# A change to a kernel

A Trainium2 kernel in raw Bass. Each change is traced through the code before it is run; then its result is given, and at the end why.

## The inputs

From the reference program:

~~~python
D_MODEL = 1024
BATCH = 1
SEQ = 256
DEPTH = 2
D_FF = 2816
EPS = 1e-6
NSA_HEADS = 8
NSA_KV_GROUPS = 2
HEAD_DIM = 64
NSA_WIDTH = NSA_HEADS * HEAD_DIM
KV_WIDTH = NSA_KV_GROUPS * HEAD_DIM
CMP_BLOCK = 32
CMP_STRIDE = 16
CMP_HIDDEN = 128
SLC_BLOCK = 64
RATIO = SLC_BLOCK // CMP_STRIDE
SLC_TOP_N = 16
WINDOW = 512
Q_BLOCK = 128
FORCE_BONUS = 1e4
CONV_WIDTH = 512
CONV_K = 3
IN_SIZES = (NSA_WIDTH, 3 * NSA_HEADS, KV_WIDTH, KV_WIDTH, KV_WIDTH, KV_WIDTH,
            KV_WIDTH, KV_WIDTH, CONV_WIDTH, CONV_WIDTH, CONV_WIDTH)
IN_COLS = sum(IN_SIZES)
IN_SPLITS = tuple(int(s) for s in np.cumsum(IN_SIZES)[:-1])
MIX_OUT = NSA_WIDTH + CONV_WIDTH
RWKV_HEAD = 64
RWKV_HEADS = D_MODEL // RWKV_HEAD
DECAY_LORA = 64
AAA_LORA = 64
GATE_LORA = 128
LNX_EPS = 64e-5
DEPTH_2 = 1
MEM_LEN = 256
SSD_HEADS = 16
SSD_HEAD_DIM = 64
SSD_INNER = SSD_HEADS * SSD_HEAD_DIM
SSD_GROUPS = 4
SSD_STATE = 128
SSD_CONV = 4
SSD_CHUNK = 128
ATT_HEADS = 16
ATT_HEAD_DIM = 64
KV_RANK = 256
def setup_inputs(seed=0):
    out = dict(first_inputs(seed))
    for name, value in second_inputs(seed + 1).items():
        if name != "x":
            out[name + "_2"] = value
    for name, value in third_inputs(seed + 2).items():
        if name != "x":
            out[name + "_3"] = value
    return out
def setup_inputs(seed=0):
    import zlib
    import numpy as np
    out = dict(_drawn_inputs(seed))
    spreads = {}
    factors = {'gla_b_gate_3': 3.42, 'gla_norm_3': 35.028, 'kv_norm_3': 23.006, 'swa_sinks_3': 64.0}
    for name, (base, spread) in spreads.items():
        noise = np.random.default_rng([zlib.crc32(name.encode()), seed]).standard_normal(out[name].shape)
        drawn = base * np.exp(spread * noise) if base else spread * noise
        out[name] = __import__('jax').numpy.asarray(drawn.astype(out[name].dtype))
    for name, factor in factors.items():
        out[name] = (out[name] * factor).astype(out[name].dtype)
    return out
~~~

## The kernel

This version passes the check below. Parts that the changes do not touch are left out, as marked.

~~~python
import itertools
from contextlib import ExitStack
import numpy as np
import concourse.bass as bass
from concourse import mybir
P = 128
D = 1024
FF = 2816
NF = FF // P
T1 = 256
T3 = 272
NPAR = 2
SLOT = 2048
NRAW = 8
NHI = 5
UNIT = 1024
# ... lines 17 to 22 left out
AX_X = mybir.AxisListType.X
FFNS = ("l0_ffn1", "l0_ffn2", "l1_ffn1", "l1_ffn2")
def table(sizes):
    at, out = 0, {}
# ... lines 27 to 30 left out
COLS, NCOL = table(
# ... lines 32 to 34 left out
    + [(f"ln{i}_{s}_2", 8) for i in range(1, 5) for s in "gb"]
    + [("conv_w_2", 64), ("conv_b_2", 16), ("d_skip_2c", 8), ("ssd_norm_w_2", 8), ("kv_norm_w_2", 2)]
    + [("norm_gains_3", 96), ("kv_norm_3", 8), ("gla_b_gate_3", 4), ("gla_norm_3", 2)])
ROWS, NROW = table([("dt_bias_2", 16), ("a_log_2", 16), ("d_skip_2", 16), ("swa_sinks_3", 16)])
# ... lines 39 to 45 stand in the diff
    def put(name, a):
        at, n = CSTS[name]
        a = np.asarray(a, np.float32)
        c[:a.shape[0], at:at + n] = a.reshape(a.shape[0], -1)
# ... lines 50 to 68 left out
    put("nlow", -low[0])
    put("nup", -up.astype(np.float32))
    put("id64", ih == jh)
    put("mask64", np.concatenate([ih < jh, ih <= jh], 1))
# ... lines 73 to 80 stand in the diff
    cos, sin, turn = np.ones((P, T3), np.float32), np.zeros((P, T3), np.float32), np.zeros((P, P), np.float32)
    for h in (0, 64):
        for x in (0, 8):
            cos[h + x:h + x + 8] = np.cos(ang)
# ... lines 85 to 93 left out
def bc(ap, *shape):
    full = list(ap.shape) + list(shape)
    for _ in shape:
        ap = ap.unsqueeze(len(ap.shape))
    return ap.broadcast_to(full)
def bc_mid(ap, n):
    return ap.unsqueeze(1).broadcast_to([ap.shape[0], n] + list(ap.shape[1:]))
class Sig:
    def __init__(self, h, b, n):
        self.h, self.b, self.n = h, b, n
# ... lines 104 to 106 left out
class Line:
    def __init__(self, e, own):
        self.e, self.own, self.n, self.top = e, own, 0, {}
    def wait_ge(self, h, v):
        if self.top.get(id(h), 0) < v:
            self.top[id(h)] = v
            self.e.wait_ge(h, v)
    def mark(self, inst):
        inst.then_inc(self.own, 1)
        self.n += 1
    def turn(self):
        self.wait_ge(self.own, self.n)
    def tt(self, o, a, b, op):
        return self.e.tensor_tensor(o, a, b, op)
    def ts(self, o, a, s1, s2, op0, op1=None):
        if s2 is None:
            return self.e.tensor_scalar(o, a, s1, None, op0)
        return self.e.tensor_scalar(o, a, s1, s2, op0, op1)
    def stt(self, o, a, s, b, op0, op1):
        return self.e.scalar_tensor_tensor(o, a, s, b, op0, op1)
    def cp(self, o, a):
        return self.e.tensor_copy(o, a)
    def red(self, o, a, op):
        return self.e.tensor_reduce(o, a, AX_X, op)
    def act(self, o, a, f, **kw):
        return self.e.activation(o, a, f, **kw)
    def mm(self, o, a, b, first=True, final=True, loose=False):
        return self.e.matmul(o, a, b, start=first, stop=final, skip_group_check=loose)
    def mm3(self, o, a, b, first=True, final=True, loose=False):
# ... lines 136 to 138 left out
    def tr(self, o, a, ident):
        return self.e.transpose(o, a, ident)
def p3(ap, k):
    return ap.rearrange("p (k t) -> p k t", k=k)
class Weights:
    def __init__(self, K):
        self.K, self.units = K, []
        self.raw, at = K.place("raw", NRAW * UNIT)
        self.lo_ = K.alias("lo", at, NRAW * UNIT)
        self.hi_, _ = K.place("hi", NHI * UNIT, F32R)
        self.landed = [K.sem(f"raw{i}") for i in range(NRAW)]
        self.cvh, self.cvl, self.cvp, self.done = [K.sem(n) for n in ("cvh", "cvl", "cvp", "wdone")]
        self.at_act = self.at_dve = self.at_pool = self.nring = 0
        self.his, self.before, self.last = [], [], {}
    def add(self, *aps, spare=None, at=()):
        first, at = len(self.units), list(at)
# ... lines 155 to 177 left out
    def hi(self, act, upto):
        for w in range(self.at_act, min(upto, len(self.units))):
# ... lines 180 to 183 left out
            act.act(self.views(w)[0], self.raw[:, r:r + UNIT], ACT.Copy).then_inc(self.cvh, 1)
# ... lines 185 to 188 left out
        hi, lo = self.views(w)
        return e.tt(lo, self.raw[:, r:r + UNIT], hi.bitcast(F32), ALU.subtract)
    def lo(self, dve, upto):
        for w in range(self.at_dve, min(upto, len(self.units))):
            if w % 3 != 2:
                self.low(dve, w).then_inc(self.cvl, 1)
            self.at_dve = w + 1
    def lo_pool(self, pool, upto):
        for w in range(self.at_pool, min(upto, len(self.units))):
            if w % 3 == 2:
                self.low(pool, w).then_inc(self.cvp, 1)
            self.at_pool = w + 1
# ... lines 201 to 205 left out
    def used(self, w):
        return self.done, w + 1
class K:
    def __init__(self, nc, ctx, d, out):
        self.nc, self.ctx, self.d, self.out = nc, ctx, d, out
        self.sems, self.count, self.owns, self.nown = {}, {}, [], 0
        self.mem = self.hybrid = None
        self.at = (nc.sbuf_base + 63) // 64 * 64
        self.W = Weights(self)
        self.par, _ = self.place("par", NPAR * SLOT)
        self.cst, self.cols, self.rows = [self.place(n, w)[0] for n, w in
                                          (("cst", NCST), ("cols", NCOL + P), ("rows", NROW))]
        self.xT = p3(self.place("xT", 8 * T3)[0][:, :], 8)
        h, at = self.place("hT_hi", 8 * T3)
        self.Hf, self.H = p3(h[:, :], 8), p3(self.alias("hh", at, 8 * T3)[:, :], 8)
        l, at = self.place("hT_lo", 8 * T3)
        self.Lf, self.L = p3(l[:, :], 8), p3(self.alias("hl", at, 8 * T3)[:, :], 8)
        self.HL = (self.H, self.L)
        self.yT = p3(self.place("yT", 8 * T3)[0][:, :], 8)
        self.sq_, at = self.place("sq", 8 * T3)
# ... lines 226 to 235 stand in the diff
        self.at += (4 * n + 63) // 64 * 64
        return self.nc.alloc_sbuf_tensor_at(name, [P, n], dt, offset=at), at
    def alias(self, name, at, n, dt=F32R):
        return self.nc.alloc_sbuf_tensor_at(name, [P, n], dt, offset=at)
    def over(self, name, start, k, T):
        return p3(self.alias(name, self.Aat + 4 * start, k * T)[:, :], k)
    def carve(self, start=0):
        pos = self.pos = [start]
# ... lines 244 to 252 left out
    def sem(self, name):
        if name not in self.sems:
            self.sems[name] = self.ctx.enter_context(self.nc.semaphore("s_" + name))
        return self.sems[name]
    def sig(self, name, n):
        b = self.count.get(name, 0)
        self.count[name] = b + n
        return Sig(self.sem(name), b, n)
# ... lines 261 to 267 left out
    def c(self, name, j=None, w=128):
        at, n = CSTS[name]
        if j is None:
            return self.cst[:, at:at + n]
        return self.cst[:, at + j * w:at + (j + 1) * w]
    def col(self, name, j):
        at = COLS[name][0] + j
        return self.cols[:, at:at + 1]
    def row(self, name):
        at, n = ROWS[name]
        return self.rows[:, at:at + n]
def tiles(T):
    return ((0, 0, P), (1, P, P)) + (((2, T1, T3 - T1),) if T == T3 else ())
class Enter:
    def __init__(self, K):
        self.K = K
        self.xl = [K.sem(f"xload{i}") for i in range(4)]
        self.cg, self.cl, self.c2 = K.sem("cgain"), K.sem("cload"), K.sem("cload2")
        self.asked = False
    def sp(self, sp):
        K, W = self.K, self.K.W
# ... lines 289 to 299 left out
    def loaded(self):
        return self.cl, 32
    def all(self, e):
        e.wait_ge(*self.gains())
        e.wait_ge(*self.loaded())
    def tables(self, pool):
        K, late = self.K, self.asked
# ... lines 307 to 321 left out
class Store:
    def __init__(self, K, prev):
        self.K, self.prev, self.ol = K, prev, K.sem("out")
    def pe(self, pe):
        pass
    def act(self, act):
        for k in range(8):
            self.prev.upd_act(act, k)
    def dve(self, dve):
        for k in range(8):
            self.prev.upd_dve(dve, k)
    def pool(self, pool):
        self.prev.upd_pool(pool)
# ... lines 335 to 339 left out
class Norm:
    def __init__(self, K, T, mult, add, bank, sq=None):
        self.K, self.T, self.mult, self.add, self.bank = K, T, mult, add, bank
        self.sq = K.sq if sq is None else sq
        self.sum, self.var, self.rs, self.spr = [K.sig(n, 1) for n in ("nsum", "nvar", "nrs", "nspr")]
        self.r = K.small[:, 300:303]
        self.parts = [(P, 0, 2)] + ([(16, 2, 3)] if T == T3 else [])
        self.out = K.ps[bank + 1][:, 0:T]
    def sums(self, pe, parts, first=True, final=True):
        K, ps = self.K, self.K.ps[self.bank]
# ... lines 350 to 358 left out
        ps = self.K.ps[self.bank]
# ... lines 360 to 371 left out
    def power(self, pool):
        half = self.K.c("half")
        pool.wait_ge(*self.var(0))
        for n, a, b in self.parts:
            t = pool.tt(self.r[0:n, a:b], self.r[0:n, a:b], half[0:n, :].broadcast_to([n, b - a]), ALU.pow)
        t.then_inc(self.rs.h, 1)
    def spread(self, pe):
        K = self.K
        pe.wait_ge(*self.rs(0))
        for m, c, n in tiles(self.T):
            t = pe.mm(self.out[:, c:c + n], self.r[0:n, m:m + 1].broadcast_to([n, P]), K.ident[0:n, 0:n])
        t.then_inc(self.spr.h, 1)
class RmsExit:
    BANK = 6
    def __init__(self, K, T, down, gain, j, half, over=None, sq=None):
        self.K, self.T, self.down, self.over = K, T, down, over
        self.sq = K.sq if sq is None else sq
        self.gain = lambda k: K.col(gain, j * 8 + k)
        f = 4.0 if half else 1.0
        self.norm = Norm(K, T, f / D, f * 1e-6, self.BANK, self.sq)
        self.y, self.ysq, self.pr, self.xu = [K.sig(*a) for a in (("y", 8), ("ysq", 8), ("pair", 3), ("xu", 8))]
        down.early = self.early
# ... lines 394 to 399 left out
    def pe(self, pe):
        self.norm.sums(pe, [(4, self.pr(2)), (6, self.ysq(6)), (7, self.ysq(7))], False, True)
        self.norm.spread(pe)
    def act(self, act):
        K, T = self.K, self.T
# ... lines 405 to 410 left out
        K, T = self.K, self.T
# ... lines 412 to 421 left out
    def pool(self, pool):
        self.K.W.lo_pool(pool, self.down.upto(4))
        self.norm.power(pool)
        self.K.W.lo_pool(pool, self.down.upto(5))
# ... lines 426 to 430 left out
        K, T = self.K, self.T
# ... lines 432 to 438 left out
class LayerExit:
    def __init__(self, K, T, down, n, half):
        self.K, self.T, self.down, self.n = K, T, down, n
        self.f = 2.0 if half else 1.0
        self.norm = Norm(K, T, 1.0 / D, self.f * self.f * 1e-5, 6)
        self.y, self.mn, self.yc, self.ysq, self.pr = [
            K.sig(*a) for a in (("y", 8), ("mean", 1), ("yc", 8), ("ysq", 8), ("pair", 3))]
# ... lines 446 to 448 left out
        K, T = self.K, self.T
# ... lines 450 to 456 left out
    def pe(self, pe):
        self.means(pe)
        self.norm.sums(pe, self.squares())
        self.norm.spread(pe)
    def act(self, act):
        K, T = self.K, self.T
        K.W.hi(act, self.down.upto(5))
        for k in range(8):
            act.wait_ge(*self.yc(k))
            act.act(K.sq[:, k, 0:T], K.yT[:, k, 0:T], ACT.Square).then_inc(self.ysq.h, 1)
    def dve(self, dve):
        K, T = self.K, self.T
        for n in range(8):
            dve.wait_ge(*self.down.bank(n))
# ... lines 471 to 474 left out
        dve.wait_ge(*self.mn(0))
        dve.wait_ge(*self.y(7))
        for k in range(8):
            y = K.yT[:, k, 0:T]
            dve.stt(y, self.mean[:, 0:T], -1.0 / D, y, ALU.mult, ALU.add).then_inc(self.yc.h, 1)
            if k in (3, 5, 7):
                i = k - 3
                dve.wait_ge(*self.ysq(i + 1))
                dve.tt(K.sq[:, i, 0:T], K.sq[:, i, 0:T], K.sq[:, i + 1, 0:T], ALU.add).then_inc(self.pr.h, 1)
        self.norm.variance(dve)
    def pool(self, pool):
        self.K.W.lo_pool(pool, self.down.upto(5))
        self.norm.power(pool)
    def x(self, k):
        return self.xa(k)
    def upd_act(self, act, k):
        K, T = self.K, self.T
        act.wait_ge(*self.yn(k))
        act.act(K.xT[:, k, 0:T], K.yT[:, k, 0:T], ACT.Identity,
                bias=K.col(f"ln{self.n}_b_2", k)).then_inc(self.xa.h, 1)
    def upd_dve(self, dve, k):
        K, T = self.K, self.T
        dve.wait_ge(*self.norm.spr(0))
        y = K.yT[:, k, 0:T]
        dve.stt(y, y, K.col(f"ln{self.n}_g_2", k), self.norm.out, ALU.mult, ALU.mult).then_inc(self.yn.h, 1)
# ... lines 500 to 510 stand in the diff
    def act(self, act):
        K, T = self.K, self.T
        if self.start:
            act.wait_ge(*K.enter.gains())
# ... lines 515 to 527 left out
    def high(self, act, k):
        act.wait_ge(*self.prev.x(k))
        act.act(self.K.H[:, k, 0:self.T], self.K.xT[:, k, 0:self.T], ACT.Copy, scale=self.gain(k)).then_inc(self.hh.h, 1)
    def square(self, act, k):
        act.act(self.K.sq[:, k, 0:self.T], self.K.xT[:, k, 0:self.T], ACT.Square).then_inc(self.sq.h, 1)
    def dve(self, dve):
        K, T = self.K, self.T
        if self.start:
            dve.wait_ge(*K.enter.gains())
        self.prev.upd_dve(dve, 0)
        for k in range(8):
# ... lines 539 to 541 left out
            dve.wait_ge(*self.hh(k))
            dve.stt(K.L[:, k, 0:T], K.xT[:, k, 0:T], self.gain(k), K.H[:, k, 0:T].bitcast(F32),
                    ALU.mult, ALU.subtract).then_inc(self.hl.h, 1)
# ... lines 545 to 547 left out
        for k in (0, 2, 4, 6):
            dve.wait_ge(*self.sq(k + 1))
            dve.tt(K.sq[:, k, 0:T], K.sq[:, k, 0:T], K.sq[:, k + 1, 0:T], ALU.add).then_inc(self.pr.h, 1)
        self.norm.variance(dve, then=(self.var, self.after))
    def pool(self, pool):
        self.prev.upd_pool(pool)
    def scale(self, act):
        act.wait_ge(*self.norm.spr(0))
        act.act(self.K.rstd[:, 2, 0:self.T], self.norm.out, ACT.Copy).then_inc(self.rs.h, 1)
class Split:
    def __init__(self, K, T, prev):
        self.K, self.T, self.prev = K, T, prev
        self.hh, self.hl = K.sig("hh", 8), K.sig("hl", 8)
    def act(self, act):
        K, T = self.K, self.T
# ... lines 563 to 569 left out
        K, T = self.K, self.T
# ... lines 571 to 578 left out
    def pool(self, pool):
        self.prev.upd_pool(pool)
class Full:
    def __init__(self, K, T, prev, gain, j=0, parts=True):
        self.K, self.T, self.prev, self.parts = K, T, prev, parts
        self.gain = lambda k: K.col(gain, j * 8 + k)
        self.sq, self.wh = K.sig("sq", 8), K.sig("whole", 8)
        if parts:
            self.hh, self.hl = K.sig("hh", 8), K.sig("hl", 8)
        self.norm = Norm(K, T, 1.0 / D, 1e-6, 4)
    def pe(self, pe):
        self.norm.sums(pe, [(k, self.sq(k)) for k in range(8)])
        self.norm.spread(pe)
    def act(self, act):
        K, T = self.K, self.T
# ... lines 594 to 601 left out
        K, T = self.K, self.T
# ... lines 603 to 615 left out
    def pool(self, pool):
        self.prev.upd_pool(pool)
        self.norm.power(pool)
class Down:
    BANKS = (6, 7, 0, 1, 2, 3, 4, 5)
    def __init__(self, K, T, name, src, nk, ready, free=None, spare=()):
        self.K, self.T, self.src, self.nk, self.ready, self.free = K, T, src, nk, ready, free
        self.u = K.W.add(*[K.d[name][j] for j in range(nk)], spare=spare, at=range(nk - len(spare), nk))
        self.after = self.u + nk
# ... lines 625 to 632 left out
    def bank(self, n):
        return self.fin(n) if n < 7 else self.K.W.used(self.u + self.nk - 1)
    def pe(self, pe):
        K, T, nk = self.K, self.T, self.nk
# ... lines 637 to 653 left out
    def act(self, act):
        for k in range(self.nk - 3):
            self.K.W.hi(act, min(self.u + k + self.ahead, self.upto(3)))
    def dve(self, dve):
        for k in range(self.nk - 3):
            self.K.W.lo(dve, min(self.u + k + self.ahead, self.upto(3)))
    def pool(self, pool):
        for k in range(self.nk - 3):
            self.K.W.lo_pool(pool, min(self.u + k + self.ahead, self.upto(3)))
class Ffn:
    def __init__(self, K, T, wg, wu, wd, entry, exit_):
        self.K, self.T, self.entry = K, T, entry
# ... lines 666 to 670 left out
        self.down = Down(K, T, wd, K.hf, NF, self.hfl, lambda n: self.mul(NF - 4 + n // 2), K.spare)
        self.exit = exit_(self.down)
        self.next = len(K.W.units)
    def pair(self, j):
# ... lines 675 to 677 left out
        K, T = self.K, self.T
# ... lines 679 to 683 left out
        K, T = self.K, self.T
# ... lines 685 to 706 left out
        K, T, W, u = self.K, self.T, self.K.W, self.u
# ... lines 708 to 729 left out
        K, T, W, u = self.K, self.T, self.K.W, self.u
# ... lines 731 to 752 left out
        K, W, u = self.K, self.K.W, self.u
# ... lines 754 to 766 left out
class Evacs:
    def __init__(self, K, who):
        self.who = who
        self.by = {"A": K.sig("eva", who.count("A")), "D": K.sig("evd", who.count("D"))}
# ... lines 771 to 774 left out
class Param:
    def __init__(self, K, slot, *loads):
        self.K, self.slot, self.loads = K, slot, loads
        self.name = f"par{slot}"
        K.count[self.name] = K.count.get(self.name, 0) + 16 * len(loads)
        self.v = K.count[self.name]
    def view(self, i=0):
        off, w, p0, p1, _ = self.loads[i]
        return self.K.par[p0:p1, self.slot * SLOT + off:self.slot * SLOT + off + w]
    def load(self, pool):
        for i, (_, _, _, _, src) in enumerate(self.loads):
# ... lines 786 to 788 left out
class Mixer:
    def lin(self, pe, u, ps, src, T, ready=None):
        W = self.K.W
# ... lines 792 to 797 left out
    def first(self, pe, u, banks, src, T, ready):
        W = self.K.W
# ... lines 800 to 809 left out
        self.K, self.entry = K, entry
        d = K.d
        self.u = K.W.add(*[d["nsa_in"][j] for j in range(20)], *[d["nsa_v"][j] for j in range(2)])
        buf = K.carve(0)
        self.qT = buf(4 * T1, 4, T1)
        self.kD = {s: buf(2 * T1, 2, T1) for s in ("ks", "kw")}
        self.kp = [buf(2 * T1, 2, T1) for _ in range(2)]
        self.V = buf(2 * T1, 2, T1)
# ... lines 818 to 823 left out
        spare = [K.alias(f"nsas{i}", K.Aat + 4 * (K.pos[0] + UNIT * i), UNIT)[:, :] for i in range(3)]
        self.S = buf(16 * T1, 8, 2, T1)
        self.S3 = buf(16 * 16, 2, 8, 16)
        self.E = buf(960, 2, 16, 2, 15)
        self.PT = buf(4 * 4 * P, 4, 4, P)
        self.PC = buf(16 * P, 2, 8, P)
        self.mix = (K.sqR, K.over("nsal", K.pos[0], 8, T1))
# ... lines 831 to 839 left out
        self.sc, self.mx, self.ex, self.pr, self.tr, self.pta, self.pv, self.oh, self.ol = [
            K.sig(n, 8) for n in ("scores", "rowmax", "exps", "probs", "turned", "pta", "pv", "oh", "ol")]
        self.down = Down(K, T1, "nsa_out", self.mix, 8, lambda k: self.ol(4 + k) if k < 4 else self.chl(k - 4), spare=spare)
        self.exit = exit_(self.down)
        self.next = len(K.W.units)
        self.st = [(K.small[:, 64 * u:64 * u + 4], K.small[:, 64 * u + 16:64 * u + 20]) for u in range(4)]
# ... lines 846 to 849 left out
        K, W, ps, ev = self.K, self.K.W, self.K.ps, self.ev
        src = K.HL
# ... lines 852 to 899 left out
        K = self.K
# ... lines 901 to 909 left out
        K, m, u = self.K, w // 4, w % 4
# ... lines 911 to 925 left out
        K = self.K
# ... lines 927 to 946 left out
        K, m, u = self.K, w // 4, w % 4
# ... lines 948 to 960 left out
        K, m, u = self.K, w // 4, w % 4
# ... lines 962 to 974 left out
    def out(self, w):
        return self.K.ps[(7, 4)[w % 2]][:, 0:P]
    def act(self, act):
        K, W, ps, ev = self.K, self.K.W, self.K.ps, self.ev
# ... lines 979 to 1032 left out
        mx, den = self.st[u]
# ... lines 1034 to 1837 left out
class Hybrid(Mixer):
# ... lines 1839 to 2023 left out
    def group(self, pe, n):
        m, gr = n // 4, n % 4
        tc = slice(m * P, (m + 1) * P)
        G, L, _ = self.gbanks(n)
# ... lines 2028 to 2452 left out
    def decay(self, dve, n):
        K, m, gr = self.K, n // 4, n % 4
        G, L, _ = self.gbanks(n)
# ... lines 2456 to 2759 left out
    def __init__(self, K, prev):
        self.K, self.prev = K, prev
        self.pm = Param(K, 0, (0, P, 0, P, K.d["meta_tokens_3"]))
        self.mc = K.sig("metac", 1)
        K.T = T3
        self.asked = False
# ... lines 2766 to 2769 left out
    def pe(self, pe):
        pass
    def act(self, act):
        pass
    def dve(self, dve):
        K = self.K
        dve.wait_ge(*self.pm.have())
        dve.cp(K.xT[:, :, T1:T3], p3(self.pm.view(), 8)).then_inc(self.mc.h, 1)
    def pool(self, pool):
        pool.wait_ge(*self.K.enter.loaded())
        self.load(pool)
# ... lines 2781 to 2793 left out
class Gla(Mixer):
# ... lines 2795 to 2893 left out
    def scores(self, pe, h):
# ... lines 2895 to 2917 left out
    def sums(self, pe, h):
# ... lines 2919 to 2926 left out
    def spread(self, pe, h):
# ... lines 2928 to 3077 left out
    def masked(self, dve, h):
# ... lines 3079 to 3091 left out
    def normed(self, dve, h):
        K, T = self.K, T3
        dve.wait_ge(*self.osc(h))
        if h > 2:
            dve.wait_ge(*self.ol(h - 3))
# ... lines 3097 to 3100 left out
    def low(self, dve, h):
        dve.wait_ge(*self.oh(h))
        dve.tt(self.mix[1][:, 2 * h:2 * h + 2, 0:T3], self.os[:, h % 3],
               self.mix[0][:, 2 * h:2 * h + 2, 0:T3].bitcast(F32), ALU.subtract).then_inc(self.ol.h, 1)
    def pool(self, pool):
        K, W = self.K, self.K.W
        pool.wait_ge(*K.enter.loaded())
# ... lines 3108 to 3129 left out
class Rope:
    def __init__(self, K, n, name):
        self.K = K
        self.qs, self.rm, self.t1, self.t2 = [K.own(name + "_" + s, n) for s in ("in", "rot", "cos", "sin")]
# ... lines 3134 to 3145 stand in the diff
    def __init__(self, K, entry):
        K.begin()
        self.K, self.entry, self.exit = K, entry, self
# ... lines 3149 to 3171 left out
    def act(self, act):
        K, W, ps, T = self.K, self.K.W, self.K.ps, T3
        self.entry.act(act)
        for j in range(4):
            act.wait_ge(*W.used(self.u + j))
            act.act(self.fm[:, j, :], ps[j][:, 0:T], ACT.Copy).then_inc((self.rope.qs if j < 2 else self.vf).h, 1)
# ... lines 3178 to 3183 stand in the diff
        self.entry.dve(dve)
        for j in range(4):
            W.lo(dve, self.u + j + 6)
# ... lines 3187 to 3193 stand in the diff
                t = dve.tt(self.kD[64:128, 2 * j + r, :], x, y, ALU.add)
            t.then_inc(self.ke.h, 1)
        dve.wait_ge(*self.tv(0))
        dve.cp(self.V[:, 1, :], ps[1][:, 0:256]).then_inc(self.vd.h, 1)
    def pool(self, pool):
        K, W = self.K, self.K.W
        pool.wait_ge(*K.enter.loaded())
        K.enter.tables(pool)
        K.enter.have(pool)
# ... lines 3203 to 3209 stand in the diff
        pass
    def upd_dve(self, dve, k):
        pass
# ... lines 3213 to 3218 stand in the diff
        sg, T = K.own, T3
# ... lines 3220 to 3287 stand in the diff
        pe.wait_ge(*self.m4(0))
        for h in range(16):
            t = pe.tr(K.ps[7][0:16, h * 16:h * 16 + 16], self.S2[0:16, h, :], K.ident[0:16, 0:16])
        t.then_inc(self.m5.h, 1)
    def meta_values(self, pe):
        K = self.K
        pe.wait_ge(*self.m6(0))
        for h in range(16):
            o = 64 * (h % 2)
            t = pe.mm(K.ps[7][o:o + 64, 256 + h // 2 * 16:272 + h // 2 * 16], self.V[0:16, 2, h // 4 * 64:h // 4 * 64 + 64],
# ... lines 3298 to 3376 stand in the diff
        self.down.act(act)
        self.exit.act(act)
# ... lines 3379 to 3422 stand in the diff
               self.mix[0][:, :, T1:T3].bitcast(F32), ALU.subtract).then_inc(self.m8.h, 1)
        self.down.dve(dve)
# ... lines 3425 to 3472 stand in the diff
        dve.mark(dve.tt(mx, mx, K.row("swa_sinks_3")[0:16], ALU.max))
        dve.turn()
        dve.mark(dve.tt(e, K.row("swa_sinks_3")[0:16], mx, ALU.subtract))
        dve.tt(self.S2[0:16], self.S2[0:16], bc(mx, 16), ALU.subtract).then_inc(self.m2.h, 1)
    def meta_probs(self, dve):
        _, den, e = self.st2
# ... lines 3479 to 3484 left out
        dve.mark(dve.e.reciprocal(den, den))
        dve.turn()
# ... lines 3487 to 3499 stand in the diff
def build(K, stages):
    made = [Enter(K)]
    K.enter = made[0]
# ... lines 3503 to 3505 left out
    def rms(gain, j, half, scaled, sq=None):
        return lambda down: RmsExit(K, K.T, down, gain, j, half, K.small[:, 0:3] if scaled else None, sq)
# ... lines 3508 to 3518 left out
    plan = [
# ... lines 3520 to 3530 left out
        lambda p: ffn3(p, 0, 0),
        lambda p: Gla(K, Full(K, T3, p, "norm_gains_3", 2), rms("norm_gains_3", 3, False, False, K.Hf)),
# ... lines 3533 to 3539 stand in the diff
        made.append(plan[i](exit_of(made[-1])))
    return made, Store(K, exit_of(made[-1]))
def program(nc, arrays, stages):
    d = {n: nc.dram_tensor("in_" + n, a.shape, F32, kind="ExternalInput").ap() for n, a in arrays.items()}
    out = nc.dram_tensor("out_0", (D // P, P, T1), F32, kind="ExternalOutput").ap()
    with ExitStack() as ctx:
# ... lines 3546 to 3558 left out
        def _(_):
# ... lines 3560 to 3562 left out
        def _(_):
# ... lines 3564 to 3568 left out
        def _(_):
# ... lines 3570 to 3574 left out
        def _(_):
# ... lines 3576 to 3580 left out
        def _(_):
# ... lines 3582 to 3671 left out
~~~

## The check

Each version is built for the chip and then run in the instruction-level simulator with its race detector on. The run must end, and the outputs must be finite and agree with the reference within bounds. A version can fail by a data race, a semaphore race, a deadlock, NaN or inf, wrong values, a read of memory that it has not written, or a refusal by the build. The simulator fills memory that was never written with NaN and refuses most reads of bytes that still belong to an earlier tile.

## Change 1, to the kernel above

~~~diff
--- before.py
+++ after.py
@@ -39,7 +39,7 @@
 NEAR = 257
 CSTS, NCST = table([
     ("ident", 128), ("ones", 128), ("half", 1), ("alibi", 512), ("alibi_cmp", 32), ("m64", 256), ("suf64", 128),
-    ("chunk", 2), ("level", 320), ("mask64", 128), ("id64", 64), ("nlow", 64), ("nup", 64), ("tri128", 128), ("suf128", 128), ("swa", 272), ("cos", 272), ("sin", 272), ("turn", 128),
+    ("chunk", 2), ("level", 320), ("mask64", 128), ("id64", 64), ("nlow", 64), ("nup", 64), ("tri128", 128), ("suf128", 128), ("swa", 288), ("swab", 128), ("cos", 272), ("sin", 272), ("turn", 128),
     ("reset", 272)])
 def constants():
     c = np.zeros((P, NCST), np.float32)
@@ -73,8 +73,9 @@
     put("tri128", i <= j)
     put("suf128", i > j)
     put("half", np.full((P, 1), -0.5))
-    keep = np.concatenate([j > i, j <= i, np.ones((P, 16), bool)], 1)
+    keep = np.concatenate([j <= i, np.ones((P, 32), bool), j <= i], 1)
     put("swa", np.where(keep, 0.0, BIG))
+    put("swab", j > i)
     freq = np.float32(500000.0) ** (-np.arange(0, 16, 2, dtype=np.float32) / np.float32(16))
     at = np.concatenate([np.arange(16, T3), np.arange(16)]).astype(np.float32)
     ang = at[None, :] * freq[:, None].astype(np.float32)
@@ -226,10 +227,11 @@
         self.sq, self.sqR = p3(self.sq_[:, :], 8), p3(self.alias("sqr", at, 8 * T3)[:, :], 8)
         self.rstd = p3(self.place("rstd", 3 * T3)[0][:, :], 3)
         self.tmp = p3(self.place("tmp", 4 * T3)[0][:, :], 4)
-        self.small, _ = self.place("small", 512)
+        self.small, _ = self.place("small", 464)
         self.NA = (nc.sbuf_usable_end - self.at) // 4 // 16 * 16
         self.A, self.Aat = self.place("arena", self.NA)
-        self.ps = [ctx.enter_context(nc.psum_tensor(f"ps{i}", [P, 512], F32)) for i in range(8)]
+        self.banks = ctx.enter_context(nc.psum_tensor("ps", [P, 8, 512], F32))
+        self.ps = [self.banks[:, i, :] for i in range(8)]
         self.ident, self.ones = self.c("ident"), self.c("ones")
     def place(self, name, n, dt=F32):
         at = self.at
@@ -500,11 +502,12 @@
     def upd_pool(self, pool):
         pass
 class Lazy:
-    def __init__(self, K, T, prev, gain, j):
+    def __init__(self, K, T, prev, gain, j, kept=True):
         self.K, self.T, self.prev = K, T, prev
         self.gain = lambda k: K.col(gain, j * 8 + k)
-        self.hh, self.hl, self.sq, self.pr, self.rs = [
-            K.sig(*a) for a in (("hh", 8), ("hl", 8), ("sq", 8), ("pair", 4), ("rstd", 1))]
+        self.hh, self.hl, self.sq, self.pr = [K.sig(*a) for a in (("hh", 8), ("hl", 8), ("sq", 8), ("pair", 4))]
+        if kept:
+            self.rs = K.sig("rstd", 1)
         self.norm = Norm(K, T, 1.0 / D, 1e-6, 4)
         self.start = isinstance(prev, Enter)
         self.var, self.after = K.small[:, 0:3], 4e-6
@@ -3134,12 +3137,12 @@
     def pe(self, pe, j, src, bank):
         pe.wait_ge(*self.qs(j))
         pe.mm(bank[:, 0:T3], self.K.c("turn"), src).then_inc(self.rm.h, 1)
-    def pool(self, pool, j, src, t1):
+    def pool(self, pool, j, src, t1, cos):
         pool.wait_ge(*self.qs(j))
-        pool.tt(t1, src, self.K.c("cos"), ALU.mult).then_inc(self.t1.h, 1)
-    def dve(self, dve, j, t2, bank):
+        pool.tt(t1, src, cos, ALU.mult).then_inc(self.t1.h, 1)
+    def dve(self, dve, j, t2, bank, sin):
         dve.wait_ge(*self.rm(j))
-        dve.tt(t2, bank[:, 0:T3], self.K.c("sin"), ALU.mult).then_inc(self.t2.h, 1)
+        dve.tt(t2, bank[:, 0:T3], sin, ALU.mult).then_inc(self.t2.h, 1)
         dve.wait_ge(*self.t2(j))
         dve.wait_ge(*self.t1(j))
 class Shared(Mixer):
@@ -3178,6 +3181,7 @@
             W.hi(act, self.u + j + 6)
         act.wait_ge(*self.tv(0))
         act.act(self.V[:, 0, :], ps[0][:, 0:256], ACT.Copy)
+        act.act(self.V[32:48, 2, :], ps[7][0:16, 0:256], ACT.Copy)
         act.act(self.V[0:16, 2, :], ps[7][0:16, 0:256], ACT.Copy).then_inc(self.va.h, 1)
     def dve(self, dve):
         K, W, ps, T = self.K, self.K.W, self.K.ps, T3
@@ -3187,7 +3191,7 @@
         K.enter.have(dve)
         for j in range(2):
             t1, t2 = self.t1[:, j, :], self.t2[:, j, :]
-            self.rope.dve(dve, j, t2, ps[4 + 2 * j])
+            self.rope.dve(dve, j, t2, ps[4 + 2 * j], K.c("sin"))
             for r in range(2):
                 x, y = t1[64 * r:64 * r + 64, :], t2[64 * r:64 * r + 64, :]
                 dve.tt(self.kD[0:64, 2 * j + r, :], x, y, ALU.add)
@@ -3203,7 +3207,7 @@
         self.entry.pool(pool)
         W.lo_pool(pool, self.next + 5)
         for j in range(2):
-            self.rope.pool(pool, j, self.fm[:, j, :], self.t1[:, j, :])
+            self.rope.pool(pool, j, self.fm[:, j, :], self.t1[:, j, :], K.c("cos"))
     def x(self, k):
         return self.entry.prev.x(k)
     def upd_act(self, act, k):
@@ -3213,6 +3217,7 @@
     def upd_pool(self, pool):
         pass
 class Swa(Mixer):
+    SINK = (144, 159)
     def __init__(self, K, entry, exit_):
         K.begin()
         self.K, self.entry = K, entry
@@ -3220,68 +3225,83 @@
         self.u = K.W.add(*[K.d["swa_q"][j] for j in range(8)])
         buf = K.carve(0)
         self.qT = buf(8 * T, 8, T)
-        self.S = buf(8 * T, 4, 2, T)
-        self.PT = buf(2 * 4 * P, 2, 4, P)
-        self.PM = buf(2 * 2 * P, 2, 2, P)
-        self.qs, self.t1, self.t2 = [buf(2 * T, 2, T) for _ in range(3)]
+        self.S = buf(16 * 304 + 48)
+        spare = [K.alias(f"sws{i}", K.Aat + 4 * (K.pos[0] + UNIT * i), UNIT)[:, :] for i in range(3)]
+        self.PT = buf(4 * 256, 4, 256)
+        self.PN, self.PB = [buf(2 * 256, 2, 256) for _ in range(2)]
+        self.PM = buf(4 * P, 4, P)
+        self.cos, self.sin = buf(T), buf(T)
+        self.qs = buf(4 * T, 4, T)
+        self.t1, self.t2 = buf(4 * T, 4, T), buf(2 * T, 2, T)
         self.S2, self.P2 = buf(256, 16, 16), buf(256, 16, 16)
         self.mix = (K.sqR, K.over("swal", K.pos[0], 8, T))
         buf(8 * T)
         self.kD, self.V = K.kD3, K.V3
         self.rope = Rope(K, 8, "sw")
-        self.rq = sg("sw_q", 8)
-        self.sc, self.mx, self.es, self.ex, self.pr, self.tr, self.pta, self.pv, self.oh, self.ol = [
-            K.sig(x, 16) for x in ("scores", "rowmax", "sink", "exps", "probs", "turned", "pta", "pv", "oh", "ol")]
+        self.rq, self.tb = sg("sw_q", 8), sg("sw_tab", 1)
+        self.pad, self.snk = K.sig("sw_pad", 1), K.sig("sw_sink", 1)
+        self.mn, self.mb = sg("sw_now", 8), sg("sw_back", 8)
+        self.sc, self.mx, self.ex, self.pr, self.tr, self.pta, self.pv, self.oh, self.ol = [
+            K.sig(x, 16) for x in ("scores", "rowmax", "exps", "probs", "turned", "pta", "pv", "oh", "ol")]
         (self.m0, self.m1, self.m2, self.m3, self.m4, self.m5, self.m6, self.m7, self.m8, self.mh) = [
             sg("sw_m" + str(i), 1) for i in range(10)]
-        self.st = [[K.small[:, 64 * i + 16 * x:64 * i + 16 * x + 2] for x in range(3)] for i in range(4)]
+        self.st = [(K.small[:, 64 + 4 * w:66 + 4 * w], K.small[:, 66 + 4 * w:68 + 4 * w]) for w in range(16)]
         self.st2 = [K.small[0:16, 320 + 16 * x:336 + 16 * x] for x in range(3)]
-        self.down = Down(K, T, "swa_out", self.mix, 8, lambda k: self.ol(2 * k + 1), spare=K.spare)
+        self.down = Down(K, T, "swa_out", self.mix, 8, lambda k: self.ol(2 * k + 1), spare=spare)
         self.exit = exit_(self.down)
         self.next = len(K.W.units)
-    KEYS = (((0, P), (T1, 16)), ((0, T3),))
-    WIDE = (144, 272)
+    def row(self, w):
+        return self.S[:, 304 * w:304 * w + 352]
+    def two(self, x, stride, n):
+        return x[:, 0:2 * stride].rearrange("p (r c) -> p r c", r=2)[:, :, 0:n]
     def pe(self, pe):
         K, ps, T = self.K, self.K.ps, T3
-        self.entry.pe(pe)
-        self.first(pe, self.u, (ps[7], ps[6]), K.HL, T, self.entry.hl)
+        self.first(pe, self.u, ps[0:4], K.HL, T, self.entry.hl)
+        self.entry.norm.sums(pe, [(2 * i, self.entry.pr(i)) for i in range(4)])
         K.enter.have(pe)
         for j in range(2):
             self.rope.pe(pe, j, self.qs[:, j, :], self.product(j))
-        for i in range(21):
+        self.entry.norm.spread(pe)
+        for j in (2, 3):
+            pe.wait_ge(*self.rope.t2(j - 2))
+            self.rope.pe(pe, j, self.qs[:, j, :], self.product(j))
+        for i in range(23):
             if i < 16:
                 self.scores(pe, i)
-            if i % 2 and i < 12:
+            if i % 2 and 4 < i < 12:
                 j = (i + 3) // 2
                 pe.wait_ge(*self.rope.t2(j - 1))
                 self.lin(pe, self.u + j, ps[7], K.HL, T)
             if 2 < i < 19:
                 self.turn(pe, i - 3)
-            if i % 2 == 0 and 0 < i < 14:
+            if i % 2 == 0 and 5 < i < 14:
                 j = (i + 2) // 2
-                self.rope.pe(pe, j, self.qs[:, j % 2, :], self.product(j))
-            if i > 4:
-                self.values(pe, i - 5)
-            if i == 13:
+                self.rope.pe(pe, j, self.qs[:, j % 4, :], self.product(j))
+            if i > 5 and i - 6 < 16:
+                self.values(pe, i - 6)
+            if i == 14:
                 self.meta_scores(pe)
-            if i == 16:
+            if i == 17:
                 self.meta_turn(pe)
-            if i == 18:
+            if i == 19:
                 self.meta_values(pe)
         pe.wait_ge(*self.ol(15))
         pe.wait_ge(*self.m8(0))
         self.down.pe(pe)
         self.exit.pe(pe)
     def product(self, j):
-        return self.K.ps[4 + j if j < 2 else 7]
+        return self.K.ps[6 + j % 2 if j < 4 else 7]
     def meta_scores(self, pe):
         K = self.K
         pe.wait_ge(*self.rq(7))
-        pe.wait_ge(*self.mx(12))
-        for h in range(16):
-            o = 64 * (h % 2)
-            t = pe.mm(K.ps[h % 2][0:16, h // 2 * 16:h // 2 * 16 + 16], self.qT[o:o + 64, h // 2, T1:T3],
-                      self.kD[o:o + 64, h // 4, T1:T3])
+        for r in range(2):
+            for u in range(8):
+                o, h = 64 * r, 2 * u + r
+                t = pe.mm(K.ps[7][0:16, h * 16:h * 16 + 16], self.qT[o:o + 64, u, T1:T3],
+                          self.kD[o:o + 64, u // 2, T1:T3])
+            if r == 0:
+                pe.mark(t)
+                pe.turn()
         t.then_inc(self.m0.h, 1)
     def meta_turn(self, pe):
         K = self.K
@@ -3298,79 +3318,83 @@
                       self.P2[0:16, h, :])
         t.then_inc(self.m7.h, 1)
     def scores(self, pe, w):
-        K, u, m = self.K, w // 2, w % 2
+        u, m = w // 2, w % 2
         pe.wait_ge(*self.rq(u))
-        if w > 1:
+        if w < 2:
+            pe.wait_ge(*self.rope.qs(2 * w + 1))
+        else:
             pe.wait_ge(*self.mx(w - 2))
-        if w == 14:
-            pe.wait_ge(*self.m1(0))
-        for r in range(2):
-            o, at = 64 * r, 0
-            for c, n in self.KEYS[m]:
-                t = pe.mm(K.ps[w % 2 * 2 + r][:, at:at + n], self.qT[o:o + 64, u, m * P:(m + 1) * P],
+        parts = ((0, 16), m * P, P), ((P, 0), T1, 16), ((256, 256), 0, P)
+        for at, c, n in parts[:2 + m]:
+            for r in range(2):
+                o = 64 * r
+                t = pe.mm(self.K.ps[w % 2 * 2 + r][:, at[r]:at[r] + n], self.qT[o:o + 64, u, m * P:(m + 1) * P],
                           self.kD[o:o + 64, u // 2, c:c + n])
-                at += n
         t.then_inc(self.sc.h, 1)
     def turn(self, pe, w):
-        K, u, m = self.K, w // 2, w % 2
+        b = self.K.ps[4]
         pe.wait_ge(*self.pr(w))
         if w:
             pe.wait_ge(*self.pta(w - 1))
         else:
-            pe.wait_ge(*self.rope.t2(1))
+            pe.wait_ge(*self.tb(0))
         for r in range(2):
-            for c in range(m + 1):
-                at = (r * (m + 1) + c) * P
-                pe.tr(K.ps[4][:, at:at + P], self.S[:, w % 4, r, c * P:(c + 1) * P], K.ident)
-            c = P * (m + 1)
-            t = pe.tr(K.ps[5][0:16, r * P:(r + 1) * P], self.S[:, w % 4, r, c:c + 16], K.ident)
+            pe.tr(b[:, r * P:(r + 1) * P], self.row(w)[:, 176 * r:176 * r + P], self.K.ident)
+        t = pe.tr(b[0:48, 256:384], self.row(w)[:, P:176], self.K.ident)
         t.then_inc(self.tr.h, 1)
     def out(self, w):
-        return self.K.ps[6][:, 0:P]
+        return self.K.ps[5 + w % 2][:, 0:P]
     def values(self, pe, w):
-        K, u, m = self.K, w // 2, w % 2
-        kv = u // 2 * 64
+        u, m = w // 2, w % 2
+        kv = slice(u // 2 * 64, u // 2 * 64 + 64)
         pe.wait_ge(*self.pta(w))
-        if w:
-            pe.wait_ge(*self.ol(w - 1))
+        if m:
+            pe.wait_ge(*self.mn(u))
+            pe.wait_ge(*self.mb(u))
+        if w > 1:
+            pe.wait_ge(*self.ol(w - 2))
         else:
-            pe.wait_ge(*self.rope.qs(1))
+            pe.wait_ge(*self.rope.t2(3))
         for r in range(2):
-            out = self.out(w)[64 * r:64 * r + 64, :]
-            for c in range(m + 1):
-                pe.mm(out, self.V[:, c, kv:kv + 64], self.PT[:, w % 2, r * (m + 1) + c, :], c == 0, False)
-            t = pe.mm(out, self.V[0:16, 2, kv:kv + 64], self.PM[0:16, w % 2, r, :], False, True)
+            out, c = self.out(w)[64 * r:64 * r + 64, :], slice(r * P, (r + 1) * P)
+            if m:
+                pe.mm(out, self.V[:, 0, kv], self.PB[:, u % 2, c], True, False)
+                pe.mm(out, self.V[:, 1, kv], self.PN[:, u % 2, c], False, False)
+            else:
+                pe.mm(out, self.V[:, 0, kv], self.PT[:, w % 4, c], True, False)
+            o = 32 * r
+            t = pe.mm(out, self.V[o:o + 16, 2, kv], self.PM[o:o + 16, w % 4, :], False, True)
         t.then_inc(self.pv.h, 1)
     def act(self, act):
         K, W, ps, T = self.K, self.K.W, self.K.ps, T3
         self.entry.act(act)
-        for j in range(2):
-            self.query(act, j, ps[7 - j])
-        for i in range(22):
-            if i > 5:
-                w = i - 6
+        for j in range(4):
+            self.query(act, j, ps[j])
+        for i in range(24):
+            if i > 6 and i - 7 < 16:
+                w = i - 7
                 act.wait_ge(*self.pv(w))
                 act.act(self.mix[0][:, w // 2, w % 2 * P:(w % 2 + 1) * P], self.out(w), ACT.Copy).then_inc(self.oh.h, 1)
             if 3 < i < 20:
                 w = i - 4
-                m, n = w % 2, 2 * (w % 2 + 1)
                 act.wait_ge(*self.tr(w))
-                act.act(self.PT[:, w % 2, 0:n, :], ps[4][:, 0:n * P].rearrange("p (n t) -> p n t", n=n), ACT.Copy)
-                act.act(self.PM[0:16, w % 2], ps[5][0:16, 0:256].rearrange("p (r t) -> p r t", r=2),
-                        ACT.Copy).then_inc(self.pta.h, 1)
+                if w > 3:
+                    act.wait_ge(*self.pv(w - 4))
+                act.act(self.PT[:, w % 4, :], ps[4][:, 0:256], ACT.Copy)
+                act.act(self.PM[0:48, w % 4, :], ps[4][0:48, 256:384], ACT.Copy).then_inc(self.pta.h, 1)
             if 0 < i < 17:
                 self.exps(act, i - 1)
-            if i % 2 and i < 12:
+            if i % 2 and 4 < i < 12:
                 self.query(act, (i + 3) // 2, ps[7])
-            if i == 14:
+            if i == 15:
                 act.wait_ge(*self.m2(0))
                 act.act(self.st2[2], self.st2[2], ACT.Exp)
                 act.act(self.S2[0:16], self.S2[0:16], ACT.Exp).then_inc(self.m3.h, 1)
-            if i == 17:
+            if i == 18:
                 act.wait_ge(*self.m5(0))
                 act.act(self.P2[0:16], ps[7][0:16, 0:256].rearrange("p (h t) -> p h t", h=16),
                         ACT.Copy).then_inc(self.m6.h, 1)
-            if i == 19:
+            if i == 20:
                 act.wait_ge(*self.m7(0))
                 act.act(self.mix[0][:, :, T1:T3], ps[7][:, 256:384].rearrange("p (u t) -> p u t", u=8),
                         ACT.Copy).then_inc(self.mh.h, 1)
@@ -3379,44 +3403,49 @@
         W.hi(act, self.next + 5)
     def query(self, act, j, bank):
         act.wait_ge(*self.K.W.used(self.u + j))
-        if j > 1:
-            act.wait_ge(*self.rq(j - 2))
-        act.act(self.qs[:, j % 2, :], bank[:, 0:T3], ACT.Copy, scale=0.125).then_inc(self.rope.qs.h, 1)
+        if j > 3:
+            act.wait_ge(*self.rq(j - 4))
+        act.act(self.qs[:, j % 4, :], bank[:, 0:T3], ACT.Copy, scale=0.125).then_inc(self.rope.qs.h, 1)
         self.K.W.hi(act, self.u + j + 6)
     def exps(self, act, w):
-        n = self.WIDE[w % 2]
-        mx, den, e = self.st[w % 4]
+        mx, den = self.st[w]
         act.wait_ge(*self.mx(w))
-        act.act(e, e, ACT.Exp)
+        s = self.two(self.row(w), 159, 145)
         for r in range(2):
-            s = self.S[:, w % 4, r, 0:n]
-            t = act.act(s, s, ACT.Exp, bias=mx[:, r:r + 1], accum_out=den[:, r:r + 1])
+            t = act.act(s[:, r], s[:, r], ACT.Exp, bias=mx[:, r:r + 1], accum_out=den[:, r:r + 1])
         t.then_inc(self.ex.h, 1)
     def dve(self, dve):
         K, W, ps, T = self.K, self.K.W, self.K.ps, T3
         self.entry.dve(dve)
         K.enter.have(dve)
-        W.lo(dve, self.u + 7)
-        for j in range(2):
+        dve.wait_ge(*self.entry.norm.spr(0))
+        dve.mark(dve.tt(self.cos, K.c("cos"), self.entry.norm.out, ALU.mult))
+        dve.tt(self.sin, K.c("sin"), self.entry.norm.out, ALU.mult).then_inc(self.tb.h, 1)
+        dve.wait_ge(*self.tb(0))
+        W.lo(dve, self.u + 6)
+        for j in range(4):
             self.rotated(dve, j)
-        for i in range(22):
+        for i in range(24):
             if 1 < i < 18:
                 self.probs(dve, i - 2)
             if i < 16:
                 self.rowmax(dve, i)
+            if i % 2 == 0 and 5 < i < 14:
+                self.rotated(dve, (i + 2) // 2)
+            if i % 2 == 0 and 5 < i < 22:
+                u = (i - 6) // 2
+                self.masked(dve, u, self.PN, "tri128", self.mn)
             if i % 2 and i < 12:
                 W.lo(dve, self.u + (i + 3) // 2 + 6)
-            if i % 2 == 0 and 0 < i < 14:
-                self.rotated(dve, (i + 2) // 2)
-            if i == 15:
+            if i == 16:
                 self.meta_probs(dve)
-            if i > 5:
-                w = i - 6
+            if i > 6 and i - 7 < 16:
+                w = i - 7
                 c = slice(w % 2 * P, (w % 2 + 1) * P)
                 dve.wait_ge(*self.oh(w))
                 dve.tt(self.mix[1][:, w // 2, c], self.out(w), self.mix[0][:, w // 2, c].bitcast(F32),
                        ALU.subtract).then_inc(self.ol.h, 1)
-            if i == 13:
+            if i == 14:
                 self.meta_max(dve)
         dve.wait_ge(*self.mh(0))
         dve.tt(self.mix[1][:, :, T1:T3], ps[7][:, 256:384].rearrange("p (u t) -> p u t", u=8),
@@ -3425,48 +3454,44 @@
         self.exit.dve(dve)
         W.lo(dve, self.next + 5)
     def rotated(self, dve, j):
-        t1, t2 = self.t1[:, j % 2, :], self.t2[:, j % 2, :]
-        self.rope.dve(dve, j, t2, self.product(j))
+        t1, t2 = self.t1[:, j % 4, :], self.t2[:, j % 2, :]
+        self.rope.dve(dve, j, t2, self.product(j), self.sin)
         dve.tt(self.qT[:, j, :], t1, t2, ALU.add).then_inc(self.rq.h, 1)
+    def masked(self, e, u, to, mask, done):
+        e.wait_ge(*self.pta(2 * u + 1))
+        if u > 1:
+            e.wait_ge(*self.pv(2 * u - 3))
+        e.tt(to[:, u % 2, :].rearrange("p (r t) -> p r t", r=2),
+             self.PT[:, (2 * u + 1) % 4, :].rearrange("p (r t) -> p r t", r=2),
+             bc_mid(self.K.c(mask), 2), ALU.mult).then_inc(done.h, 1)
     def rowmax(self, dve, w):
-        K, u, m = self.K, w // 2, w % 2
-        n = self.WIDE[m]
-        mx, _, e = self.st[w % 4]
-        sink = K.row("swa_sinks_3")[:, 2 * u:2 * u + 2]
+        K, m = self.K, w % 2
+        mx, _ = self.st[w]
+        S = self.row(w)
         dve.wait_ge(*self.sc(w))
-        if w > 3:
-            dve.wait_ge(*self.tr(w - 4))
-        for r in range(2):
-            dve.mark(dve.tt(self.S[:, w % 4, r, 0:n], K.ps[w % 2 * 2 + r][:, 0:n], K.c("swa")[:, 272 - n:272], ALU.add))
+        dve.wait_ge(*self.snk(0))
+        b = K.banks[:, w % 2 * 2:w % 2 * 2 + 2, :]
+        dve.mark(dve.tt(self.two(S, 160, 144), b[:, :, 0:144],
+                        K.c("swa").rearrange("p (r c) -> p r c", r=2), ALU.add))
         dve.turn()
-        dve.mark(dve.red(mx, self.S[:, w % 4, :, 0:n], ALU.max))
-        dve.turn()
-        dve.mark(dve.tt(mx, mx, sink, ALU.max))
-        dve.turn()
-        dve.mark(dve.ts(mx, mx, -1.0, None, ALU.mult))
-        dve.turn()
-        dve.tt(e, sink, mx, ALU.add).then_inc(self.mx.h, 1)
+        if m:
+            dve.mark(dve.e.copy_predicated(self.two(S, 176, P), bc_mid(K.c("swab").bitcast(mybir.dt.uint32), 2),
+                                           b[:, :, 256:384]))
+            dve.turn()
+        dve.e.tensor_reduce(mx, self.two(S, 159, 145), AX_X, ALU.max, negate=True).then_inc(self.mx.h, 1)
     def probs(self, dve, w):
-        n = self.WIDE[w % 2]
-        _, den, e = self.st[w % 4]
+        _, den = self.st[w]
         dve.wait_ge(*self.ex(w))
-        dve.mark(dve.tt(den, den, e, ALU.add))
-        dve.turn()
         dve.mark(dve.e.reciprocal(den, den))
         dve.turn()
-        for r in range(2):
-            s = self.S[:, w % 4, r, 0:n]
-            t = dve.ts(s, s, den[:, r:r + 1], None, ALU.mult)
-        t.then_inc(self.pr.h, 1)
+        s = self.two(self.row(w), 160, 144)
+        dve.tt(s, s, bc(den, 144), ALU.mult).then_inc(self.pr.h, 1)
     def meta_max(self, dve):
         K = self.K
         mx, _, e = self.st2
-        s4 = self.S2[0:16].rearrange("p (u r) t -> p r u t", r=2)
         dve.wait_ge(*self.m0(0))
-        for r in range(2):
-            t = dve.tt(s4[:, r], K.ps[r][0:16, 0:P].rearrange("p (u t) -> p u t", u=8),
-                       bc_mid(K.c("swa")[0:16, P:P + 16], 8), ALU.add)
-        t.then_inc(self.m1.h, 1)
+        dve.tt(self.S2[0:16], K.ps[7][0:16, 0:256].rearrange("p (h t) -> p h t", h=16),
+               bc_mid(K.c("swa")[0:16, 0:16], 16), ALU.add).then_inc(self.m1.h, 1)
         dve.wait_ge(*self.m1(0))
         dve.mark(dve.red(mx, self.S2[0:16], ALU.max))
         dve.turn()
@@ -3487,13 +3512,30 @@
         dve.tt(s, s, bc(den, 16), ALU.mult).then_inc(self.m4.h, 1)
     def pool(self, pool):
         K, W = self.K, self.K.W
-        pool.wait_ge(*K.enter.loaded())
+        K.enter.all(pool)
         K.enter.tables(pool)
         K.enter.have(pool)
+        if self.u:
+            pool.wait_ge(*W.used(self.u - 1))
+        rows = self.S[:, 0:16 * 304].rearrange("p (u m c) -> p m u c", m=2, c=304)
+        pool.e.memset(self.S[:, 0:16 * 304].rearrange("p (w c) -> p w c", c=304)[:, :, 144:160], 0.0).then_inc(self.pad.h, 1)
+        pool.wait_ge(*self.pad(0))
+        sinks = K.row("swa_sinks_3").rearrange("p (u r) -> p r u", r=2)
+        for r in range(2):
+            for m in range(2):
+                t = pool.cp(rows[:, m, :, self.SINK[r]], sinks[:, r])
+        t.then_inc(self.snk.h, 1)
         self.entry.pool(pool)
+        self.entry.norm.power(pool)
+        W.lo_pool(pool, self.u + 6)
+        pool.wait_ge(*self.tb(0))
         for j in range(8):
+            self.rope.pool(pool, j, self.qs[:, j % 4, :], self.t1[:, j % 4, :], self.cos)
             W.lo_pool(pool, self.u + j + 6)
-            self.rope.pool(pool, j, self.qs[:, j % 2, :], self.t1[:, j % 2, :])
+            if j > 3:
+                self.masked(pool, j - 4, self.PB, "suf128", self.mb)
+        for u in range(4, 8):
+            self.masked(pool, u, self.PB, "suf128", self.mb)
         self.down.pool(pool)
         self.exit.pool(pool)
         W.lo_pool(pool, self.next + 5)
@@ -3533,7 +3575,7 @@
         lambda p: ffn3(p, 0, 1),
         lambda p: Shared(K, Full(K, T3, p, "kv_norm_3")),
         lambda p: ffn3(p, 1, 0),
-        lambda p: Swa(K, Full(K, T3, p, "norm_gains_3", 8), rms("norm_gains_3", 9, False, False, K.Hf)),
+        lambda p: Swa(K, Lazy(K, T3, p, "norm_gains_3", 8, False), rms("norm_gains_3", 9, False, False, K.Hf)),
         lambda p: ffn3(p, 1, 1),
     ]
     for i in stages:
~~~

### Trace

1. Hunks in order.
 - Constants: `swa` grows to 288 columns, `swab` is new.
 - `small` shrinks 512→464. PSUM becomes one tensor `banks` with views `ps[i]`.
 - `Lazy` gains `kept`. `Rope` takes its tables as arguments.
 - `Shared` also writes `V[32:48, 2, :]`.
 - `Swa.__init__`: 16 rows of S, new PT/PN/PB/PM, qs, t1, cos, sin, `spare`, and signals `tb`, `pad`, `snk`, `mn`, `mb`.
 - PE: four first banks, rope on banks 6/7, turn on 4, values on 5/6, meta on 7.
 - ACT, DVE and Pool bodies follow. The plan swaps `Full` for `Lazy`.

2. Row layout. `row(w)` starts at 304w. Head r=0 has keys at 0..127 and meta at 128..143; r=1 has meta at 160..175 and keys at 176..303, since PSUM offsets are `(0, 16)` and `(P, 0)` and r=1 lands at 160+. The mask is tri, 32 ones, tri; split in two 144s it gives tri+16 ones and 16 ones+tri, which matches. Sinks sit at 144 and 159. `two(...,159,145)` covers 0..144 and 159..303, so the sum takes one sink each and no pad. The last row ends at 304·15+352=4912=16·304+48.

3. Are pad columns 145..158 written before the transpose of 128..175? `memset` covers 144..159 of every row, `pool.wait_ge(*self.pad(0))` precedes the sink copies, and rowmax waits `snk(0)`. Closed; the sink exponentials go to PM rows 16..31, which no matmul reads.

4. Merging of the two chunks (m=1). The copy replaces S where `swab` (j>i) is set with previous-chunk scores from columns 256..383. After transposing, key is the partition: `tri128` (i<=j) keeps current keys for V block 1, and `suf128` (i>j) keeps back keys for V block 0. Same 128-key window as the removed `j > i, j <= i` mask. The mask bitcast holds 0 or 1.0 bits; only b is in PSUM. `turn` separates the add, the predicated copy and the reduce. `negate=True` must mean minus the maximum; the Trainium skill does not say, and the name on the result reads that way.

5. Normalisation. Lazy leaves x·gain unscaled. The factor comes back as `cos`·`norm.out` and `sin`·`norm.out`, per token, on all partitions, so q is scaled after the linear turn. `power` and `spread`, which `Full` did itself, are now called by Swa, and sums use `pr(0..3)` on tiles 0,2,4,6. `rs` is omitted from the count along with its only printed increment, `scale`.

6. Prologue order as a cycle question. PE: first, sums, rope 0 and 1, spread, then rope 2 after `t2(0)`. DVE: entry, `spr`, tables, rotated 0. Pool: entry, power, `lo_pool(u+6)`, `tb`, rope. Rope 0 and 1 need only qs and banks 6/7, so spread follows unblocked. Unit u+5 needs its high half from ACT query 0, after `used(u)`. No cycle.

7. Banks. `scores` 0 and 1 wait `rope.qs(1)` and `qs(3)` before reusing 0..3. The first turn into bank 4 waits `tb`. The first values into 5 and 6 wait `rope.t2(3)`, past both `norm.out` and product 2. Bank 7: lin j=4 at i=5 waits `t2(3)`, rope 4 waits qs(4), lin 5 waits `t2(4)`, meta scores wait `rq(7)`. Out bank 5+w%2 waits `ol(w-2)`. All ordered.

8. Row tiles of PE. The PSUM page warns that different row tiles may not write one bank together. Scores send r=0 and r=1 to different banks. Meta scores do share bank 7, but `pe.mark(t)` and `pe.turn()` stand between the two halves. In `values` the K=16 matmul at rows 32..47 follows K=128 matmuls covering those same rows, and the r=0 K=16 one writes other quadrants. V at 32 and PM at 32 share a start partition; `act.act(self.V[32:48, 2, :]` fills V there, before the `va` increment.

9. Slots. PT and PM slot w%4: ACT waits `pv(w-4)`, and odd values wait `mn` and `mb`, so the masked readers are finished too. PN and PB slot u%2: `pv(2u-3)` is the odd item of u-2. qs and t1 slot j%4: query waits `rq(j-4)`, after both rope readers. t2 stays on DVE, whose own wait on `t2(j-1)` comes after the add of j-2 and before the write of j.

10. Middle trip, i=7.
 - PE: scores 7 (mx 5, rq 3), lin 5 (t2 4 from DVE i=6), turn 4 (pr 4, pta 3), values 1.
 - Values 1 needs `mb(0)`: Pool j=4 waits qs(4) from ACT i=5 and pta(1) from ACT i=5.
 - ACT: pv(0) from PE i=6, tr(3) from i=6, mx(6) from DVE i=6, then `used(u+5)`, which PE reaches before values.
 - DVE: its lo waits that query's high half, then oh(0). No ring.

11. Later trips. Values 3 at i=9 needs mb(1), behind qs(5) from ACT i=7. Values 5 at i=11 needs mb(2), behind qs(6) from ACT i=9. Values 7 at i=13 needs mb(3), behind qs(7) from ACT i=11, whose lin 7 precedes values in PE i=11. Masked u=4..7 on Pool wait only pta and pv. Meta: m0 in PE i=14, max in DVE i=14, exp in ACT i=15, probs in DVE i=16, turn at 17, copy at 18, values at 19, evacuation at 20. Last: values 15 at i=21, oh and ol at i=22, inside range(24).

12. Does `spare` overwrite live data? It covers 3072 columns after S: PT 1024, PN+PB 1024, PM 512, cos 272, 240 of sin. `W.hi` reaches u+13 at most in query 7, i.e. down units 0..4; the spare units are 5..7, converted in `down.act` after ACT waited `pv(15)`. By then PT, PB, PN, PM and the tables have no reader. If hi placement differs in the omitted `add`, it cannot be seen.

13. Early memset of the arena: `W.used(self.u - 1)` waits for the previous down projection's last unit, which reads the arena last in printed code. The wait sits before `entry.pool`, but the previous exit's Pool work was already issued, so it blocks nobody upstream.

14. Space. Constants gain 144 columns, `small` loses 48: 384 bytes less arena. Swa's own carve sums to 15600 columns; the total cannot be formed because cols, kD3 and V3 placement and the usable end are left out. `small` use in Swa tops at 368. The body of `carve` for a bare `buf(n)` is also left out.

15. Weighing. No fault was met. The riskiest access is the ACT write of spare high halves over PT and the tables, closed by `act.wait_ge(*self.pv(w))` at w=15. Residual doubt: arena space, the predicated copy's rules, and hidden `Lazy` lines. The forecast is a pass.

Verdict before the run: it passes the check (chance of passing: 77 in 100).

### Result

The version passed the check. It also gave the right result on a Trainium2 chip.

## Why change 1 passed

A near version deadlocked:

~~~text
DeadlockException: Deadlock detected!
simulate(): machine quiescent with 19 timeline(s) still parked — deadlock:
  core 0 I-13290: parked on SemWait { wait: SyncWait { sync_type: semaphore, id: 123, ant_name: Some("s_rstd"), wait_mode: sem_ge_imm, wait_value: Some(9), wait_reg: None }, receive_overhead_ns: 11 }
  core 0 I-14507: parked on SemWait { wait: SyncWait { sync_type: semaphore, id: 108, ant_name: Some("s_cvh"), wait_mode: sem_ge_imm, wait_value: Some(837), wait_reg: None }, receive_overhead_ns: 35 }
[cut]
~~~

From that version to this one:

~~~diff
--- before.py
+++ after.py
@@ -503,9 +503,10 @@
         pass
 class Lazy:
-    def __init__(self, K, T, prev, gain, j):
+    def __init__(self, K, T, prev, gain, j, kept=True):
         self.K, self.T, self.prev = K, T, prev
         self.gain = lambda k: K.col(gain, j * 8 + k)
-        self.hh, self.hl, self.sq, self.pr, self.rs = [
-            K.sig(*a) for a in (("hh", 8), ("hl", 8), ("sq", 8), ("pair", 4), ("rstd", 1))]
+        self.hh, self.hl, self.sq, self.pr = [K.sig(*a) for a in (("hh", 8), ("hl", 8), ("sq", 8), ("pair", 4))]
+        if kept:
+            self.rs = K.sig("rstd", 1)
         self.norm = Norm(K, T, 1.0 / D, 1e-6, 4)
         self.start = isinstance(prev, Enter)
@@ -3575,5 +3576,5 @@
         lambda p: Shared(K, Full(K, T3, p, "kv_norm_3")),
         lambda p: ffn3(p, 1, 0),
-        lambda p: Swa(K, Lazy(K, T3, p, "norm_gains_3", 8), rms("norm_gains_3", 9, False, False, K.Hf)),
+        lambda p: Swa(K, Lazy(K, T3, p, "norm_gains_3", 8, False), rms("norm_gains_3", 9, False, False, K.Hf)),
         lambda p: ffn3(p, 1, 1),
     ]
~~~

The place where it could most easily have broken is the reserved count on `s_rstd`. `K.sig(name, n)` adds n to a shared count, and a later `Sig` under the same name starts from that base. The only printed increment behind `self.rs` in `Lazy` is `act.act(self.K.rstd[:, 2, 0:self.T], self.norm.out, ACT.Copy).then_inc(self.rs.h, 1)` in `scale`. `Swa` takes the factor straight from `self.entry.norm.out` into `self.cos` and `self.sin`, and its printed body never calls `entry.scale`.

The passing version therefore reserves nothing: `if kept: self.rs = K.sig("rstd", 1)`, with `False` given in the plan for `Swa`.

The near version reserved one value that nothing raised. Its message shows I-13290 parked on `s_rstd` at 9. The likely reader is a later `Lazy`, whose base was one too high; the wait on `s_cvh` at 837 and the others likely follow from it. The rule comes from the code: every value reserved by `sig` needs its increment.

The other risk, ordering in the rebuilt loop, is held by waits such as `tb`, `mn`, `mb`, `pta`, `pv` and `ol`, with `mx`, `rq` and `rope.t2` among the others.

The trace in hindsight. Step 5 decided it: `rs` leaves the count together with its increment. It states that in one sentence and does not draw the consequence, a later wait one too high.

Step 13 claims too much with "the arena last in printed code". That reader is not established by printed code, since the FFN and its buffers are mostly left out. Its remark that the previous exit's Pool work "was already issued" is not shown for all of that work: `Lazy.pool` calls `self.prev.upd_pool(pool)` inside `entry.pool`, after the wait, and its body for this exit is left out. Step 12 rests on the omitted `add` and `hi`, step 14 on the omitted `carve`, and step 4 takes `negate=True` from its name.

Recounted and right: 4912 columns of S, 15600 columns carved, 240 columns of `sin` under the spare units, 384 bytes less arena.

The result settles the doubts on space, the predicated copy and the hidden `Lazy` lines; the chip run gave the right result too.

To carry over. When a stage is given an entry object that reserves values on a shared counted semaphore, check that the new stage still issues every reserved increment, or a later wait under the same name stands too high.
